# A change to a kernel

A Trainium2 kernel in Tile for eight cores. Each change is traced through the code before it is run; then its result is given, and at the end why.

## The inputs

From the reference program:

~~~python
D_MODEL = 2048
BATCH = 1
SEQ = 256
DEPTH = 2
GRID_W = 64
CTX_LEN = 256
MIX_WIDTH = D_MODEL
A_HEAD_DIM = 128
A_WIDTH = D_MODEL // 2
A_HEADS = A_WIDTH // A_HEAD_DIM
B_HEADS = 4
B_VAL_WIDTH = D_MODEL // 2
B_VAL_DIM = B_VAL_WIDTH // B_HEADS
B_KEY_WIDTH = B_VAL_WIDTH // 2
B_KEY_DIM = B_KEY_WIDTH // B_HEADS
GATE_RANK = 16
GLA_GATE_TEMP = 16.0
C_HEAD_DIM = 128
C_HEADS = D_MODEL // (2 * C_HEAD_DIM)
C_VAL_DIM = 2 * C_HEAD_DIM
Q_BLOCK = 128
CHUNK = 32
ROPE_BASE = 10000.0
EPS = 1e-6
N_EVEN = (DEPTH + 1) // 2
N_ODD = DEPTH // 2
EVEN_IN_WIDTH = 4 * A_WIDTH + 2 * B_KEY_WIDTH + B_VAL_WIDTH + 2 * GATE_RANK + MIX_WIDTH
ODD_IN_WIDTH = 4 * MIX_WIDTH
kernel_name = "hybrid_hgrn2_gla_diffattn_dit"
_drawn_inputs = setup_float32
def setup_float32(seed: int = 0) -> dict:
    key = jax.random.key(0)
    ks = jax.random.split(key, 20)
    f32 = jnp.float32
    D = D_MODEL
    def nrm(k, shape, scale):
        return jax.random.normal(k, shape, f32) * scale
    return {
        "x": nrm(ks[0], (BATCH, SEQ, D), 1.0),
        "c": nrm(ks[1], (BATCH, D), 1.0),
        "ctx": nrm(ks[2], (BATCH, CTX_LEN, D), 1.0),
        "c_ctx": nrm(ks[3], (D,), 1.0),
        "norm_gain": 1.0 + nrm(ks[4], (DEPTH, D), 0.02),
        "w_ada": nrm(ks[5], (DEPTH, D, 3 * D), 0.5 * D ** -0.5),
        "b_ada": nrm(ks[6], (DEPTH, 3 * D), 0.02),
        "lb_logits": nrm(ks[7], (DEPTH + 1, A_WIDTH), 0.1),
        "w_in_even": nrm(ks[8], (N_EVEN, D, EVEN_IN_WIDTH), D ** -0.5),
        "w_a2": nrm(ks[9], (N_EVEN, 2, GATE_RANK, B_KEY_WIDTH), GATE_RANK ** -0.5),
        "b_a2": nrm(ks[10], (N_EVEN, 2, B_KEY_WIDTH), 0.1),
        "a_out_gain": 1.0 + nrm(ks[11], (N_EVEN, A_HEAD_DIM), 0.02),
        "b_out_gain": 1.0 + nrm(ks[12], (N_EVEN, B_VAL_DIM), 0.02),
        "w_out_even": nrm(ks[13], (N_EVEN, MIX_WIDTH, D), MIX_WIDTH ** -0.5),
        "w_in_odd": nrm(ks[14], (N_ODD, D, ODD_IN_WIDTH), D ** -0.5),
        "q_norm_gain": 1.0 + nrm(ks[15], (N_ODD, C_HEAD_DIM), 0.02),
        "k_norm_gain": 1.0 + nrm(ks[16], (N_ODD, C_HEAD_DIM), 0.02),
        "lambda_qk": nrm(ks[17], (N_ODD, 4, C_HEAD_DIM), 0.1),
        "c_out_gain": 1.0 + nrm(ks[18], (N_ODD, C_VAL_DIM), 0.02),
        "w_out_odd": nrm(ks[19], (N_ODD, MIX_WIDTH, D), MIX_WIDTH ** -0.5),
    }
def setup_float32(seed=0):
    import zlib
    import numpy as np
    out = dict(_drawn_inputs(seed))
    spreads = {}
    factors = {'norm_gain': 7.25,
     'lb_logits': 8.0,
     'b_a2': 8.0,
     'a_out_gain': 8.0,
     'b_out_gain': 8.0,
     'q_norm_gain': 8.0,
     'k_norm_gain': 8.0,
     'c_out_gain': 8.0}
    for name, (base, spread) in spreads.items():
        noise = np.random.default_rng([zlib.crc32(name.encode()), seed]).standard_normal(out[name].shape)
        drawn = base * np.exp(spread * noise) if base else spread * noise
        out[name] = __import__('jax').numpy.asarray(drawn.astype(out[name].dtype))
    for name, factor in factors.items():
        out[name] = (out[name] * factor).astype(out[name].dtype)
    return out
def setup_inputs():
    return {k: jnp.asarray(v).astype(jnp.bfloat16) for k, v in setup_float32(0).items()}
~~~

## The kernel

This version passes the check below. Parts that the changes do not touch are left out, as marked.

~~~python
import numpy as np
import concourse.bass as bass
import concourse.tile as tile
from concourse import mybir
BF = mybir.dt.bfloat16
F32 = mybir.dt.float32
U16 = mybir.dt.uint16
F16 = mybir.dt.float16
F32R = mybir.dt.float32r
AF = mybir.ActivationFunctionType
OP = mybir.AluOpType
AX = mybir.AxisListType
MS = bass.MemoryType
KT = 16
SEG = 256
EPS = 1e-6
LAM_INIT = 0.8 - 0.6 * float(np.exp(-0.3 * 1))
WMSG = 516
def input_shard_spec():
    c8 = ("core_a", "core_b", "hbm")
    return {
        "w_out_even": (None, None, c8),
        "w_out_odd": (None, None, c8),
        "w_a2": (None, None, None, ("core_a", "core_b")),
        "b_a2": (None, None, ("core_a", "core_b")),
        "lb_logits": (None, c8),
        "b_out_gain": (None, "hbm"),
    }
# ... lines 29 to 46 left out
    tab = np.concatenate([ident, ones, rot, cos, sin], axis=1).astype(np.float16)
    s = np.arange(128)[:, None]
    u = np.arange(128)[None, :]
    same = (s // 64) == (u // 64)
# ... lines 51 to 57 left out
def kernel(tc, ins, outs):
    nc = tc.nc
    GROUP = [list(range(8))]
# ... lines 61 to 68 left out
    with ExitStack() as st:
        def pool(name, bufs=1, space=None):
            kw = dict(name=name, bufs=bufs)
            if space is not None:
                kw["space"] = space
            return st.enter_context(tc.tile_pool(**kw))
# ... lines 75 to 78 left out
        ps_mm = pool("ps_mm", 3, MS.PSUM)
        ps_s = pool("ps_s", 1, MS.PSUM)
# ... lines 81 to 83 left out
        ET = mybir.EngineType
# ... lines 85 to 89 left out
        wa2 = const.tile([128, 256], BF, name="wa2")
        nc.vector.memset(wa2[:], 0.0)
        ba2 = const.tile([128, 256], BF, name="ba2")
        nc.vector.memset(ba2[:], 0.0)
        def load(out_, in_, after=None, depth=2):
            i = nc.sync.dma_start(out=out_, in_=in_)
            if after is not None:
                tc.add_manual_dep(i.ins, after.ins.name,
                                  mybir.DependencyInfo(mybir.DependencyClass.Sync, mybir.DependencyReason.DATA),
                                  reason="exchange first")
            if len(hist) >= depth:
                tc.add_manual_dep(i.ins, hist[-depth].ins.name,
                                  mybir.DependencyInfo(mybir.DependencyClass.Sync, mybir.DependencyReason.DATA),
                                  reason="queue depth")
            hist.append(i)
        xs = [big.tile([128, 2, 2048], BF, name=f"xs{s}", tag="b8", bufs=4) for s in range(2)]
        load(xs[0][:, 0], ins["ctx"][0, 0:128, :])
        vc = const.tile([32, 128], BF, name="vc")
        nc.sync.dma_start(out=vc[0:16, :], in_=ins["c"].rearrange("o (k p) -> (o k) p", p=128))
        nc.sync.dma_start(out=vc[16:32, :], in_=ins["c_ctx"].rearrange("(k p) -> k p", p=128))
        tab = const.tile([128, 128 * 3 + 512], F16, name="tab")
# ... lines 111 to 121 left out
        vr = const.tile([46, 128], BF, name="vr")
        def load_ada(l, sec, after=None):
            w = wp.tile([128, KT, 256], BF, name=f"wada{l}{sec}", tag="wada", bufs=3)
            load(w[:], wada_d[l][:, :, bass.ds(pid * 256 + sec * 2048, 256)], after)
            wada[l, sec] = w
        def load_x(s, t, depth=2):
            load(xs[s][:, t], ins["ctx" if s == 0 else "x"][0, t * 128:(t + 1) * 128, :], depth=depth)
        pair = {}
        def load_blk(slot, i, nm, off, parts=1, depth=2, after=None):
            if i == 0:
                pair[slot] = wp.tile([128, 2, KT, 128], BF, name="we_" + nm, tag="wblk", bufs=5)
            w = pair[slot]
            n = KT // parts
            for q in range(parts):
                load(w[:, i, q * n:q * n + n], win_d[:, q * n:q * n + n, bass.ds(off, 128)], after, depth)
            wb[nm] = w[:, i]
# ... lines 138 to 147 left out
        vr2 = const.tile([9, 128], BF, name="vr2")
        mask = const.tile([128, 512], U16, name="mask")
        wz = const.tile([128, KT, 32], BF, name="wz")
        pm = const.tile([128, 8], F32, name="pm")
        xown = const.tile([128, 4, 256], BF, name="xown")
        lq = const.tile([128, 4, 128], BF, name="lq")
        wo_e = wp.tile([128, KT, 256], BF, name="wo_e")
        def load_odd(nm, sec, after=None):
            w = wp.tile([128, KT, 256], BF, name=f"wo_{nm}", tag="wblk", bufs=5)
            load(w[:], wod_d[:, :, bass.ds(pid * 256 + sec * 2048, 256)], after)
            wb[nm] = w
# ... lines 159 to 173 left out
            def load_wa2(g):
                for d in range(2):
                    nc.sync.dma_start(out=wa2[32 * g + 16 * d:32 * g + 16 * d + 16, d * 128:d * 128 + 128], in_=ins["w_a2"][0, d])
# ... lines 177 to 196 left out
        def act(o, i, f, bias=None, scale=None, accum=None):
            kw = {}
            if bias is not None:
                kw["bias"] = bias
            if scale is not None:
                kw["scale"] = scale
            if accum is not None:
                kw["accum_out"] = accum
            return nc.scalar.activation(out=o, in_=i, func=f, **kw)
        def mm(o, l, r, a, b):
            return nc.tensor.matmul(o, lhsT=l, rhs=r, start=a, stop=b)
        def tt(o, a, b, op):
            return nc.vector.tensor_tensor(out=o, in0=a, in1=b, op=op)
        epsc = const.tile([128, 1], F32, name="epsc")
        nc.vector.memset(epsc[:], EPS)
        onec = const.tile([128, 1], F32, name="onec")
        nc.vector.memset(onec[:], 1.0)
        def rsq(o, i, n):
            act(o, i, AF.Ln, bias=epsc[:, 0:1], scale=1.0 / n)
            act(o, o, AF.Exp, scale=-0.5)
        def logsig(x, n):
            a = tmp.tile([128, n], F32, name="ls_a", tag="ls_a")
            act(a[:], x, AF.Abs)
            act(a[:], a[:], AF.Exp, scale=-1.0)
            act(a[:], a[:], AF.Ln, bias=1.0)
            ls = tmp.tile([128, n], F32, name="ls_o", tag="ls_o")
            nc.vector.scalar_tensor_tensor(out=ls[:], in0=x, scalar=0.0, in1=a[:], op0=OP.min, op1=OP.subtract)
            return ls
        def sig_a(x, n):
            a = tmp.tile([128, n], F32, name="ls_a", tag="ls_a")
            act(a[:], x, AF.Abs)
            act(a[:], a[:], AF.Exp, scale=-1.0)
            act(a[:], a[:], AF.Ln, bias=1.0)
            return a
        def sig_b(x, n, a):
            ls = tmp.tile([128, n], F32, name="ls_o", tag="ls_o")
            nc.vector.scalar_tensor_tensor(out=ls[:], in0=x, scalar=0.0, in1=a[:], op0=OP.min, op1=OP.subtract)
            act(ls[:], ls[:], AF.Exp)
            return ls
        def sig(x, n):
            ls = logsig(x, n)
            act(ls[:], ls[:], AF.Exp)
            return ls
        turn = [0]
        def allgather(every, mine):
            turn[0] += 1
            with tc.collective(replica_groups=GROUP, shared_outs=[every], sems=1, stream=turn[0] % 3) as cc:
                (recv,) = cc.sems
                inc = cc.remote_dma_broadcast_einops(every, mine, remote_sem=recv, repeat="R p f -> S p R f")
                cc.wait_inc(recv, inc, acquire=[every])
        def mmacc(o, wt, rhs, last=True):
            for kt in range(KT):
                mm(o, wt[:, kt, :], rhs[:, kt, :], kt == 0, last and kt == KT - 1)
        scm = {(h, q): const.tile([128, 2, 2, 128], F32R, name=f"scm{h}{q}") for h in range(2) for q in range(2)}
        kim = [const.tile([128, 2, SEG], F32R, name=f"kim{h}") for h in range(2)]
# ... lines 252 to 255 left out
        zsb = [const.tile([128, SEG], F16, name=f"zsb{q}") for q in range(2)]
        SH1 = const.tile([128, 16, 32], F16, name="SH1")
        nc.gpsimd.memset(SH1[:], 0.0)
        scb = const.tile([128, 32], F16, name="scb")
        def silu_c():
            pvc = ps_t.tile([128, 32], F32, name="pvc", tag="t")
            mm(pvc[:], vc[:], ident[0:32, 0:32], True, True)
            sgc = sig(pvc[:], 32)
            nc.vector.tensor_mul(scb[:], pvc[:], sgc[:])
        vt = const.tile([128, 46], F32, name="vt")
        identf = const.tile([128, 128], F32, name="identf")
        nc.gpsimd.tensor_copy(identf[:], ident)
        identr = const.tile([128, 128], F32R, name="identr")
        nc.gpsimd.tensor_copy(identr[:], ident)
        def ada_mm(l, sec, psv):
            for j in range(2):
                for kt in range(KT):
                    mm(psv[:, j, :], wada[l, sec][:, kt, j * 128:(j + 1) * 128], scb[:, kt::16], kt == 0, kt == KT - 1)
        def ada_sec(l, sec, out_, before=None, bank=None):
            pool_, tag = bank or (ps_mm, "mm")
            ps = pool_.tile([128, 2, 2], F32, name="adaps", tag=tag)
            ada_mm(l, sec, ps)
            if before is not None:
                before()
            b0 = l * 3 + sec
            return tt(out_, ps[:], vt[:, b0:b0 + 7:6].unsqueeze(2).broadcast_to([128, 2, 2]), OP.add)
        xnT = [big.tile([128, KT, SEG], F16, name=f"xnT{s}", tag="b8", bufs=4) for s in range(2)]
        xr, xn_ = {}, {}
        def prep_sq(t, split):
            xt = xs[t // 2][:, t % 2]
            junk = tmp.tile([128, 2048], BF, name="junk", tag="E") if t < 2 else xs[0][:, 3 - t]
            ss = tmp.tile([128, 2], F32, name="ss")
            r = tmp.tile([128, 1], F32, name="xr", bufs=4)
# ... lines 289 to 300 left out
        def prep_xn(t):
            xt = xs[t // 2][:, t % 2]
            xn = tmp.tile([128, 2048], F16, name="xn", tag="E")
            nc.vector.tensor_scalar(out=xn[:], in0=xt, scalar1=xr[t][:], scalar2=None, op0=OP.mult)
            xn_[t] = xn
        trp = {}
        def prep_tr(t, g):
            prep_trm(t, g)
            prep_trc(t, g)
        def prep_trm(t, g):
            xn = xn_[t]
            pool_, tag = (ps_u, "u") if t < 3 else ((ps_s, "s"), (ps_t, "t"))[g]
            pt = pool_.tile([128, 8, 128], F16, name="xps", tag=tag)
            for k in range(8):
                kt = g * 8 + k
                nc.tensor.transpose(pt[:, k, :], xn[:, kt * 128:(kt + 1) * 128], ident)
            trp[t, g] = pt
        def prep_trc(t, g):
            pt = trp[t, g]
            dst = xnT[t // 2][:, g * 8:g * 8 + 8, (t % 2) * 128:(t % 2 + 1) * 128]
            if g == 0:
                nc.vector.tensor_copy(dst, pt[:])
            else:
                nc.scalar.copy(dst, pt[:])
        def warm(n, src=tab, w=512, bank=None):
            pool_, tag = bank or (ps_s, "s")
            pw = pool_.tile([128, 512], F32, name="pw", tag=tag)
            for _ in range(n):
                mm(pw[:, 0:w], src[:, 0:128], src[:, 0:w], True, True)
        adam = const.tile([128, 2, 2, 2], F32, name="adam")
# ... lines 331 to 336 left out
        pv = ps_t.tile([128, 46], F32, name="pv", tag="t")
# ... lines 338 to 342 left out
        adae = const.tile([128, 8, 8], F32, name="adae")
# ... lines 344 to 346 left out
        G0 = const.tile([128, 8, 4], F32, name="G0")
# ... lines 348 to 351 left out
        def gain0():
            for c in range(2):
                nc.vector.scalar_tensor_tensor(out=G0[:, :, c::2], in0=ev[:, :, 1, c::2], scalar=1.0, in1=ng, op0=OP.add, op1=OP.mult)
        vt2 = const.tile([128, 9], F32, name="vt2")
        lbm = const.tile([128, 8], F32, name="lbm")
        lb = const.tile([128, 3], F32, name="lb")
# ... lines 358 to 360 left out
        def small2():
            pv2 = ps_t.tile([128, 9], F32, name="pv2", tag="t")
            mm(pv2[:], vr2[:], ident[0:9, 0:9], True, True)
            nc.vector.tensor_copy(vt2[:], pv2[:])
            nc.vector.tensor_reduce(out=lbm[:, 0:1], in_=vt2[:, 0:3], axis=AX.X, op=OP.max, negate=True)
            act(lbm[:, 1:4], vt2[:, 0:3], AF.Exp, bias=lbm[:, 0:1])
            nc.vector.tensor_reduce(out=lbm[:, 4:5], in_=lbm[:, 1:4], axis=AX.X, op=OP.add)
            nc.vector.reciprocal(lbm[:, 4:5], lbm[:, 4:5])
            nc.vector.tensor_mul(lb[:, 0:1], lbm[:, 1:2], lbm[:, 4:5])
            nc.vector.tensor_scalar(out=lb[:, 1:2], in0=lb[:, 0:1], scalar1=-1.0, scalar2=1.0, op0=OP.mult, op1=OP.add)
            nc.vector.tensor_scalar(out=lb[:, 2:3], in0=lb[:, 0:1], scalar1=-1.0, scalar2=None, op0=OP.add)
# ... lines 372 to 385 left out
        sh1m = const.tile([128, 6], F32, name="sh1m")
        Tst = {}
        carry = {}
        def decays(head, lf, scale, s):
            P = dec_P(lf)
            return dec_E(head, scale, *dec_D(head, P, s))
        def dec_P(lf):
            P = tmp.tile([128, 513], F32, name="P", tag="P")
            nc.vector.memset(P[:, 0:1], 0.0)
            nc.vector.tensor_tensor_scan(out=P[:, 1:513], data0=onec[:].broadcast_to([128, 512]), data1=lf, initial=0.0, op0=OP.mult, op1=OP.add)
            return P
        def dec_D(head, P, s):
            D = tmp.tile([128, 2, SEG], F32, name="D", tag="D", bufs=1)
# ... lines 399 to 403 left out
            dl = tmp.tile([128, 2, 4], F32, name="dl")
            M = P[:, 0:512].rearrange("p (d c j) -> p d c j", d=2, j=64)[:, :, :, 32]
            tt(dl[:, :, 0:3], M[:, :, 1:4], M[:, :, 0:3], OP.subtract)
            if s == 0:
                cr = tmp.tile([128, 2], F32, name="cr", tag=f"cr{head}")
# ... lines 409 to 418 left out
        def dec_E(head, scale, D, dl):
            Ed = tmp.tile([128, 2, 4], F32, name="Ed", tag=f"Ed{head}")
            act(Ed[:], dl[:], AF.Exp, scale=scale)
            E = tmp.tile([128, 4, SEG], F32, name="E", tag="E")
            act(E[:, 0::3, :], D[:], AF.Exp, scale=scale)
            act(E[:, 1:3, :], D[:], AF.Exp, scale=-scale)
            return E, Ed
        class Scan:
            def __init__(self, head, s):
                self.head, self.s = head, s
            def ph1(self, q, k):
                self.ph1q(q)
                self.ph1k(k)
            def ph1q(self, q, scale=None):
                self.qd = qd = tmp.tile([128, 2, SEG], F32R, name="qd", tag="qd")
                if scale is None:
                    tt(qd[:], q.broadcast_to([128, 2, SEG]), self.E[:, 0::2, :], OP.mult)
                else:
                    nc.vector.scalar_tensor_tensor(out=qd[:], in0=q.broadcast_to([128, 2, SEG]), scalar=scale, in1=self.E[:, 0::2, :],
                                                   op0=OP.mult, op1=OP.mult)
            def ph1k(self, k):
                self.ki = ki = tmp.tile([128, 2, SEG], F32R, name="ki", tag="ki")
                tt(ki[:], k, self.E[:, 1::2, :], OP.mult)
                if self.s == 0:
                    self.ph1b()
            def ph1b(self):
                head, ki = self.head, self.ki
                for d in range(2):
                    nc.gpsimd.tensor_copy(kim[head][:, d, :].rearrange("p (c h j) -> p h c j", c=4, h=2)[:, d],
                                   ki[:, d, :].rearrange("p (c h j) -> p h c j", c=4, h=2)[:, d])
            def ph2(self):
                qd, ki, head = self.qd, self.ki, self.head
                pk = ps_t.tile([128, 2, 2, 128], F32, name="pk", tag="t")
                for d in range(2):
                    for t in range(2):
                        mm(pk[:, d, t, :], ki[:, d, t * 128:t * 128 + 128], identr[:], True, True)
                pss = ps_s.tile([128, 2, 2, 128], F32, name="pss", tag="s")
                for d in range(2):
                    for t in range(2):
                        sl = slice(t * 128, t * 128 + 128)
                        for h in range(2):
                            kk = kim[head] if h == d else ki
                            mm(pss[:, d, t, :].rearrange("p (c h j) -> p h c j", c=2, h=2)[:, h], kk[:, d, sl],
                               qd[:, d, sl].rearrange("p (c h j) -> p h c j", c=2, h=2)[:, h], True, True)
                self.pk, self.pss = pk, pss
            def kt(self):
                self.kiT = tmp.tile([128, 2, 2, 128], F32R, name="kiT", tag="kiT", bufs=1)
                nc.scalar.copy(self.kiT[:], self.pk[:])
            def cp(self):
                head, pss = self.head, self.pss
                sc = scm[head, self.s]
                nc.vector.copy_predicated(out=sc[:].rearrange("p a b c -> p (a b c)"), mask=mask[:],
                                          data=pss[:].rearrange("p a b c -> p (a b c)"))
            def ph3(self):
                head, v, kiT, Ed = self.head, self.v, self.kiT, self.Ed
                self.pu = pu = [ps_u.tile([128, 2, 2, 128], F32, name="pu", tag="u") for h in range(2)]
                for d in range(2):
                    for t in range(2):
                        for h in range(2):
                            pr = slice(h * 64, h * 64 + 64)
                            mm(pu[h][:, d, t], kiT[pr, d, t, :], v[pr, t, :], True, True)
            def chain(self):
                head, pu, Ed = self.head, self.pu, self.Ed
                self.S = S = {}
                for i in range(4):
                    for d in range(2):
                        c = i if d == 0 else 3 - i
                        U = pu[c % 2][:, d, c // 2, :]
                        prev = Tst.get((head, d))
                        T = tmp.tile([128, 128], F32, name="T", tag=f"T{head}{d}")
                        if prev is None:
                            nc.vector.tensor_copy(T[:], U)
                        else:
# ... lines 492 to 496 left out
                            Sb = tmp.tile([128, 128], F32R, name="Sb", tag=f"Sb{d}", bufs=4)
# ... lines 498 to 502 left out
                            if not (self.s == 1 and i == 3):
                                nc.vector.scalar_tensor_tensor(out=T[:], in0=prev[:], scalar=e, in1=U, op0=OP.mult, op1=OP.add)
                        Tst[head, d] = T
            def ph4(self):
                head, v, qd, S, sc = self.head, self.v, self.qd, self.S, scm[self.head, self.s]
                self.po = po = (ps_mm if (head, self.s) == (1, 0) else ps_o).tile([128, SEG], F32, name="po", tag="mm" if (head, self.s) == (1, 0) else "o")
                for t in range(2):
                    sl = slice(t * 128, t * 128 + 128)
                    todo = [(v[:, t, :], sc[:, d, t, :], sl) for d in range(2)]
                    for c in (2 * t, 2 * t + 1):
                        for d in range(2):
                            if (d, c) in S:
                                cs = slice(c * 64, c * 64 + 64)
                                todo.append((S[d, c][:], qd[:, d, cs], cs))
                    for i, (l, r, o) in enumerate(todo):
                        mm(po[:, o], l, r, i == 0, i == len(todo) - 1)
            def sqr(self):
                self.sq = sq = tmp.tile([128, SEG], BF, name="sq", tag="sqs")
                act(sq[:], self.po[:], AF.Square)
            def ph5n(self):
                self.pn = pn = ps_t.tile([128, SEG], F32, name="psN", tag="t")
                mm(pn[:], ones, self.sq[:], True, True)
            def ph5r(self):
                self.rA = rA = tmp.tile([128, SEG], F32, name="rA", tag="rA", bufs=1)
                rsq(rA[:], self.pn[:], 128.0)
            def ph5o(self):
                self.on = on = tmp.tile([128, SEG], F32, name="on", tag=f"on{self.head}")
                tt(on[:], self.po[:], self.rA[:], OP.mult)
            def ph5(self):
                head, po, sq = self.head, self.po, self.sq
                self.on = on = tmp.tile([128, SEG], F32, name="on", tag=f"on{head}")
                pn = ps_t.tile([128, 2], F32, name="psN", tag="t")
                for t in range(2):
                    mm(pn[:, t:t + 1], sq[:, t * 128:t * 128 + 128], ones[:, 0:1], True, True)
                w = 6 if self.s == 0 else 2
                ssm = sh1m if self.s == 0 else const.tile([128, 2], F32, name="ssm1")
                nc.vector.tensor_copy(ssm[:, 0:2], pn[:])
                self.sse_ = sse = const.tile([128, 8, w], F32, name=f"sse{self.s}")
                if self.s == 0:
                    allgather(sse[:], ssm[:])
                else:
                    og[0] = big.tile([128, 8, 512], F16, name="og0", tag="b8", bufs=4)
                    turn[0] += 1
                    with tc.collective(replica_groups=GROUP, shared_outs=[sse[:], og[0][:]], sems=2, stream=turn[0] % 3) as cc:
                        one = cc.remote_dma_broadcast_einops(sse[:], ssm[:], remote_sem=cc.sems[0], repeat="R p f -> S p R f")
                        two = cc.remote_dma_broadcast_einops(og[0][:], omsg[0][:, 0:512], remote_sem=cc.sems[1], repeat="R p f -> S p R f")
                        cc.wait_inc(cc.sems[0], one, acquire=[sse[:]])
                        cc.wait_inc(cc.sems[1], two, acquire=[og[0][:]])
                self.sse = sse[:, :, 0:2]
                nc.vector.tensor_copy(on[:], po[:])
            def ph6(self):
                if self.s == 0:
                    nc.vector.tensor_copy(SH1[:, :, 0:2].rearrange("p (r j) c -> p r j c", j=2), self.sse_[:, :, 2:6].rearrange("p r (j c) -> p r j c", j=2))
        sc_ = {(h, s): Scan(h, s) for h in range(2) for s in range(2)}
        hT = [None, None]
        def vproj(s, nm):
            return vcopy(vmm(s, nm))
        def vmm(s, nm):
            pv_ = ps_mm.tile([128, 2, 128], F32, name="psV", tag="mm")
            for t in range(2):
                for kt in range(KT):
                    mm(pv_[:, t, :], hT[s][:, kt, t * 128:t * 128 + 128], wb[nm][:, kt, :], kt == 0, kt == KT - 1)
            return pv_
        def vcopy(pv_):
            v = tmp.tile([128, 2, 128], F32R, name="v", tag="v", bufs=4)
            nc.scalar.copy(v[:], pv_[:])
            return v
        def projFF(s):
            X = sc_[0, s]
            X.psA = ps_mm.tile([128, 512], F32, name="psA", tag="mm")
            mmacc(X.psA[:, 0:256], wb["ff"], hT[s])
        def lat_a():
# ... lines 575 to 577 left out
            s2 = tmp.tile([128, 2], F32, name="ss")
            r2 = tmp.tile([128, 1], F32, name="xr", bufs=4)
            act(junk[:, 0:n], xt[:, 0:n], AF.Square, accum=s2[:, 0:1])
            nc.vector.scalar_tensor_tensor(out=junk[:, n:], in0=xt[:, n:], scalar=1.0, in1=xt[:, n:],
                                           op0=OP.mult, op1=OP.mult, accum_out=s2[:, 1:2])
            nc.vector.tensor_scalar(out=s2[:, 1:2], in0=s2[:, 1:2], scalar1=1.0 / 2048.0, scalar2=EPS, op0=OP.mult, op1=OP.add)
            prep_trc(1, 1)
            act(r2[:], s2[:, 0:1], AF.Ln, bias=s2[:, 1:2], scale=1.0 / 2048.0)
# ... lines 586 to 589 left out
            ss = tmp.tile([128, 2], F32, name="ss")
            r = tmp.tile([128, 1], F32, name="xr", bufs=4)
# ... lines 592 to 594 left out
            gain0()
            nc.vector.tensor_scalar(out=ss[:, 1:2], in0=ss[:, 1:2], scalar1=1.0 / 2048.0, scalar2=EPS, op0=OP.mult, op1=OP.add)
            prep_xn(2)
            act(r[:], ss[:, 0:1], AF.Ln, bias=ss[:, 1:2], scale=1.0 / 2048.0)
# ... lines 599 to 617 left out
        def projFB(s):
            psA = sc_[0, s].psA
            mmacc(psA[:, 256:512], wb["fb"], hT[s])
        def chainA(s):
            X = sc_[0, s]
# ... lines 623 to 626 left out
            lfA = tmp.tile([128, 512], F32, name="lfA", tag="D", bufs=1)
            act(lfA[:], sgA[:], AF.Ln, scale=omlb, bias=lb_)
            kA = tmp.tile([128, 2, SEG], F32, name="kA", tag=("kA", "qkB")[s], bufs=1)
            nc.vector.tensor_scalar(out=kA[:].rearrange("p a b -> p (a b)"), in0=sgA[:], scalar1=lbm1, scalar2=omlb,
                                    op0=OP.mult, op1=OP.add)
            X.E, X.Ed = decays(0, lfA[:], 1.0, s)
            X.kA = kA
        def projA2(s):
            X = sc_[0, s]
            psQ = ps_mm.tile([128, 256], F32, name="psQ", tag="mm")
            mmacc(psQ[:], wb["q"], hT[s])
            sg = sig(psQ[:], 256)
            qA = tmp.tile([128, SEG], F32, name="qA", tag="qA", bufs=1)
            nc.vector.tensor_mul(qA[:], psQ[:], sg[:])
            X.ph1(qA[:].unsqueeze(1), X.kA[:])
        def projA3(s):
            sc_[0, s].v = vproj(s, "ai")
        def zproj(s):
            psz = ps_mm.tile([128, 256], F32, name="psz", tag="mm")
            for i in range(4):
                for g in range(4):
                    mm(psz[32 * g:32 * g + 32, :], wz[:, 4 * i + g, :], hT[s][:, 4 * i + g, :], i == 0, i == 3)
            nc.vector.tensor_copy(zsb[s][:], psz[:])
        qkx = []
        qkm = tmp.tile([128, 2, SEG], F16, name="qkm", tag="omsg")
        def projQK(s):
            ps = ps_mm.tile([128, 256], F32, name="psK", tag="mm")
            mmacc(ps[:], wb["bqk"], hT[s])
            nc.scalar.copy(qkm[:, s], ps[:])
            if s == 1:
                qkx.append(big.tile([128, 8, 512], F16, name="qkx", tag="b8", bufs=4))
                allgather(qkx[0][:], qkm[:].rearrange("p a b -> p (a b)"))
        def psB_(s):
            psB = ps_mm.tile([128, 512], F32, name="psB", tag="mm")
            for d in range(2):
                mm(psB[:, d * 256:d * 256 + 256], wa2[:, d * 128:d * 128 + 128], zsb[s][:], True, False)
                mm(psB[:, d * 256:d * 256 + 256], ba2[:, d * 128:d * 128 + 128], ones[:, 0:1].broadcast_to([128, 256]), False, True)
            sc_[1, s].psB = psB
        def lsa(s):
            X = sc_[1, s]
            X.a = sig_a(X.psB[:], 512)
        def lsb(s):
            X = sc_[1, s]
            ls = tmp.tile([128, 512], F32, name="ls_o", tag="ls_o")
            nc.vector.scalar_tensor_tensor(out=ls[:], in0=X.psB[:], scalar=0.0, in1=X.a[:], op0=OP.min, op1=OP.subtract)
            X.ls = ls
        def lsP(s):
            X = sc_[1, s]
            X.P = dec_P(X.ls[:])
        def dD(s):
            X = sc_[1, s]
            X.D = dec_D(1, X.P, s)
        def dE(s):
            X = sc_[1, s]
            X.E, X.Ed = dec_E(1, 1.0 / 16.0, *X.D)
        def qk_at(i, s):
            return qkx[0][:, bass.ds((pidv // 2) * 2 + i, 1), s * 256:s * 256 + 256]
        def projBk(s):
            sc_[1, s].ph1k(qk_at(1, s).broadcast_to([128, 2, SEG]))
        def projBq(s):
            sc_[1, s].ph1q(qk_at(0, s), 128.0 ** -0.5)
        gts = {}
        def gproj(s, hd, defer=False):
            ps = ps_mm.tile([128, 256], F32, name="psG", tag="mm")
            mmacc(ps[:], wb["gA" if hd == 0 else "gB"], hT[s])
            if defer:
                return ps
            gact(s, hd, ps)
        fq = []
        fps = {}
        def queue_v(s):
            def one(t, kt):
                if (t, kt) == (0, 0):
                    fps["v", s] = ps_mm.tile([128, 2, 128], F32, name="psV", tag="mm")
                mm(fps["v", s][:, t, :], hT[s][:, kt, t * 128:t * 128 + 128], wb["bv"][:, kt, :], kt == 0, kt == KT - 1)
            def two(t, kt):
                one(t, kt)
                one(t, kt + 1)
            for t in range(2):
                for kt in range(0, KT, 2):
                    fq.append(lambda t=t, kt=kt: two(t, kt))
        def queue_g(s, hd):
            def one(kt):
                if kt == 0:
                    fps[s, hd] = ps_mm.tile([128, 256], F32, name="psG", tag="mm")
                mm(fps[s, hd][:], wb["gA" if hd == 0 else "gB"][:, kt, :], hT[s][:, kt, :], kt == 0, kt == KT - 1)
            for kt in range(KT):
                fq.append(lambda kt=kt: one(kt))
        def fill(n):
            for _ in range(n):
                fq.pop(0)()
        def gsig(ps):
            return sig_b(ps[:], 256, sig_a(ps[:], 256))
        def gact(s, hd, ps, sgg=None):
            if sgg is None:
                sgg = sig(ps[:], 256)
            g = tmp.tile([128, SEG], F32, name="gts", tag=f"gts{hd}")
            nc.vector.scalar_tensor_tensor(out=g[:], in0=ps[:], scalar=gains[hd], in1=sgg[:], op0=OP.mult, op1=OP.mult)
            gts[s, hd] = g
        omsg, og = {}, {}
        SCALE = 128.0 ** -0.5
        fsm = {}
        def fin_a(s):
            X = sc_[1, s]
            w = tmp.tile([128, 8, 2], F32, name="ssw")
            tt(w[:], X.sse, pm[:].unsqueeze(2).broadcast_to([128, 8, 2]), OP.mult)
            sm = tmp.tile([128, 2], F32, name="sm")
            nc.vector.tensor_reduce(out=sm[:], in_=w[:].rearrange("p r t -> p t r"), axis=AX.X, op=OP.add)
            rs = tmp.tile([128, 2], F32R, name="smr")
            act(sm[:], sm[:], AF.Ln, bias=epsc[:, 0:1], scale=1.0 / 256.0)
            act(rs[:], sm[:], AF.Exp, scale=-0.5)
            fsm[s] = rs
        fpb = {}
        def fin_m(s):
            sm = fsm[s]
            fpb[s] = pb = ps_s.tile([128, SEG], F32, name="prb", tag="s")
            for t in range(2):
                mm(pb[:, t * 128:t * 128 + 128], sm[:, t:t + 1].broadcast_to([128, 128]), identr[:], True, True)
        def fin(s):
            msg, sm, X = omsg[s], fsm[s], sc_[1, s]
            pb = fpb[s]
            tt(msg[:, 256:512], X.on[:], pb[:], OP.mult)
        def send_og(s):
            msg = omsg[s]
            og[s] = big.tile([128, 8, 512], F16, name=f"og{s}", tag="b8", bufs=4)
            allgather(og[s][:], msg[:, 0:512])
        def gmul(s, hd):
            X = sc_[hd, s]
            if hd == 0:
                omsg[s] = tmp.tile([128, WMSG], F16, name="omsg", tag="omsg")
                nc.gpsimd.tensor_tensor(out=omsg[s][:, 0:256], in0=X.on[:], in1=gts[s, 0][:], op=OP.mult)
            else:
                tt(X.on[:], X.on[:], gts[s, 1][:], OP.mult)
        xoT = const.tile([128, 2, 512], BF, name="xoT")
        XP = []
        def own_x():
            for j in range(2):
                pt = ps_u.tile([128, 4, 128], F32, name="xops", tag="u")
                for t in range(4):
                    mm(pt[:, t, :], xown[:, t, j * 128:j * 128 + 128], ident, True, True)
                XP.append(pt)
        def own_x_cp():
            for j in range(2):
                nc.scalar.copy(xoT[:, j], XP[j][:].rearrange("p a b -> p (a b)"))
        x1T = const.tile([128, 2, 512], F32, name="x1T")
        G1 = const.tile([128, 2, 2], F32, name="G1")
        gate0 = const.tile([128, 2, 2], F32, name="gate0")
        gate1 = const.tile([128, 2, 2], F32R, name="gate1")
        def ada1():
            ada_sec(1, 0, sh1m[:, 2:6].rearrange("p (a b) -> p a b", a=2))
        def scale1():
            ada_sec(1, 1, G1[:])
            nc.vector.scalar_tensor_tensor(out=G1[:], in0=G1[:], scalar=1.0, in1=vt[:, 44:46].unsqueeze(2).broadcast_to([128, 2, 2]),
                                           op0=OP.add, op1=OP.mult)
        yg, eo, x1_done = {}, {}, {}
        def even_out(s, js=(0, 1), hook=None, at=0):
            cond = 1 - s
            o = og[s]
            ts = slice(s * 256, s * 256 + 256)
            if s not in eo:
                msg = tmp.tile([128, WMSG], F16, name="ymsg", tag="omsg")
                sq = tmp.tile([128, 2, SEG], BF, name="sq1", tag="on0")
                eo[s] = (msg, sq)
            msg, sq = eo[s]
            for j in js:
                px = ps_mm.tile([128, SEG], F32, name="px", tag="mm")
                for kt in range(KT):
                    if kt == at and hook is not None:
                        hook()
                        hook = None
                    off = (kt // 8) * 256
                    mm(px[:], wo_e[:, kt, j * 128:j * 128 + 128], o[:, kt % 8, off:off + 256], kt == 0, kt == KT - 1)
                x1_done[s, j] = nc.vector.scalar_tensor_tensor(out=x1T[:, j, ts], in0=px[:], scalar=gate0[:, j, cond:cond + 1],
                                               in1=xoT[:, j, ts], op0=OP.mult, op1=OP.add)
                act(sq[:, j], x1T[:, j, ts], AF.Square)
                nc.vector.tensor_scalar(out=msg[:, j * 256:j * 256 + 256], in0=x1T[:, j, ts], scalar1=G1[:, j, cond:cond + 1],
                                        scalar2=None, op0=OP.mult)
        def send_y(s):
            msg, sq = eo[s]
            pn = ps_s.tile([128, 2], F32, name="pn", tag="s")
            for t in range(2):
                for j in range(2):
                    mm(pn[:, t:t + 1], sq[:, j, t * 128:t * 128 + 128], ones[:, 0:1], j == 0, j == 1)
            nc.vector.tensor_scalar(out=msg[:, 512:514], in0=pn[:], scalar1=1.0 / 2048.0, scalar2=None, op0=OP.mult)
            sent = nc.vector.scalar_tensor_tensor(out=msg[:, 514:516], in0=pn[:], scalar=1.0 / 2048.0, in1=msg[:, 512:514],
                                                  op0=OP.mult, op1=OP.subtract)
            yg[s] = big.tile([128, 8, WMSG], F16, name=f"yg{s}", tag="b8", bufs=4)
            allgather(yg[s][:], msg[:])
            return sent
        class Yv:
            def __init__(self, g):
                self.g = g
            def __getitem__(self, key):
                p, kt, sl = key
                lo = (kt % 2) * 256 + (sl.start or 0)
                hi = (kt % 2) * 256 + (sl.stop if sl.stop is not None else 256)
                return self.g[p, kt // 2, lo:hi]
        brow = {}
        def bias(nm, bank=None):
            pool_, tag = bank or (ps_mm, "mm")
            pb = pool_.tile([128, 256], F32, name="pbias", tag=tag)
            for i in range(4):
                for g in range(4):
                    mm(pb[32 * g:32 * g + 32, :], SH1[:, 4 * i + g, :], wb[nm][:, 4 * i + g, :], i == 0, i == 3)
            b = const.tile([128, 256], F16, name=f"brow_{nm}")
            nc.scalar.copy(b[:], pb[:])
            brow[nm] = b
        rcol, rrow, erow, rbc = {}, {}, {}, {}
        RI = {}
        rcr = const.tile([128, 2], F32R, name="rcr")
        def rms1_pre(s):
            ri = tmp.tile([128, 2, 128], F32R, name="rinv", tag="gts0")
            nc.vector.memset(ri[:].bitcast(F32), 0.0)
            RI[s] = ri
        def rms1(s):
            rms1_a(s)
            rms1_b(s)
        def rms1_a(s):
            cond = 1 - s
            ri = RI[s]
            sm = tmp.tile([128, 2], F32, name="sm2")
            nc.vector.tensor_reduce(out=sm[:], in_=yg[s][:, :, 512:516].rearrange("p r (h t) -> p t h r", h=2), axis=AX.XY, op=OP.add)
            ln = tmp.tile([128, 2], F32, name="ln2")
            act(ln[:], sm[:], AF.Ln, bias=epsc[:, 0:1])
            rcol[s] = const.tile([128, 2], F32, name=f"rcol{s}")
            act(rcol[s][:], ln[:], AF.Exp, scale=-0.5)
            if s == 1:
                act(rcr[:], ln[:], AF.Exp, scale=-0.5)
            act(ri[:, :, cond::32], ln[:].unsqueeze(2).broadcast_to([128, 2, 4]), AF.Exp, scale=0.5)
        def rms1_b(s):
            ri = RI[s]
            pr = ps_t.tile([128, 256], F32, name="prr", tag="t")
            for t in range(2):
                mm(pr[:, t * 128:t * 128 + 128], ri[:, t, :], identr[:], True, True)
            rrow[s] = const.tile([128, 256], F16, name=f"rrow{s}")
            nc.vector.tensor_copy(rrow[s][:], pr[:])
            erow[s] = const.tile([128, 256], BF, name=f"erow{s}")
            act(erow[s][:], pr[:], AF.Square, scale=float((32 * EPS) ** 0.5))
        qgs = const.tile([128, 1], F32, name="qgs")
        kT = tmp.tile([128, 2, 512], F16, name="kT", tag="kiT", bufs=1)
        qT = const.tile([128, 2, SEG], F16, name="qT")
        vv = tmp.tile([128, 4, 256], F16, name="vv", tag="qkB", bufs=1)
        def proj_T(s, nm, j, hooks={}):
            h = Yv(yg[s])
            pk = ps_mm.tile([128, SEG], F32, name="pkk", tag="mm")
            for kt in range(KT):
                if kt in hooks:
                    hooks[kt]()
                mm(pk[:], wb[nm][:, kt, j * 128:j * 128 + 128], h[:, kt, :], kt == 0, False)
            mm(pk[:], brow[nm][:, j * 128:j * 128 + 128], rrow[s][:], False, True)
            return pk
        class Norm:
            def __init__(self, s, ps, gn, dst, rope):
                self.s, self.ps, self.gn, self.dst, self.rope = s, ps, gn, dst, rope
                self.sq = tmp.tile([128, SEG], BF, name="sqh", tag="on1")
                act(self.sq[:], ps[:], AF.Square)
            def a(self):
                pn = ps_u.tile([128, 256], F32, name="pnh", tag="u")
                mm(pn[:], ones, self.sq[:], True, False)
                mm(pn[:], ones, erow[self.s][:], False, True)
                r = tmp.tile([128, 256], F32, name="rh", tag="ls_o")
                act(r[:], pn[:], AF.Ln, scale=1.0 / 128.0)
                act(r[:], r[:], AF.Exp, scale=-0.5)
                self.kn = self.dst if not self.rope else tmp.tile([128, SEG], F16, name="kn", tag="gts1")[:]
                nc.vector.scalar_tensor_tensor(out=self.kn, in0=self.ps[:], scalar=self.gn, in1=r[:], op0=OP.mult, op1=OP.mult)
            def b(self):
                kn = self.kn
                pr = ps_u.tile([128, SEG], F32, name="pr", tag="u")
                mm(pr[:], rot, kn, True, True)
                t1 = tmp.tile([128, SEG], F32, name="t1", tag="P")
                nc.gpsimd.tensor_tensor(out=t1[:], in0=kn, in1=cosT, op=OP.mult)
                t2 = tmp.tile([128, SEG], F32, name="t2", tag="ls_a")
                tt(t2[:], pr[:], sinT, OP.mult)
                tt(self.dst, t1[:], t2[:], OP.add)
        def odd_v(s, t, hooks={}):
            h = Yv(yg[s])
            if True:
                pv2 = ps_mm.tile([128, 256], F32, name="pvv", tag="mm")
                for kt in range(KT):
                    if kt in hooks:
                        hooks[kt]()
                    mm(pv2[:], h[:, kt, t * 128:t * 128 + 128], wb["v"][:, kt, :], kt == 0, False)
                mm(pv2[:], rrow[s][:, t * 128:t * 128 + 128], brow["v"][:], False, True)
                act(vv[:, 2 * s + t, :], pv2[:], AF.Copy, scale=rcol[s][:, t:t + 1])
        x1n = tmp.tile([128, 2, 256], F32, name="x1n", tag="D", bufs=1)
        g1b = tmp.tile([128, 256], F32, name="g1b", tag="on0")
        nlam = const.tile([128, 1], F32, name="nlam")
        cgain = const.tile([128, 2], F32, name="cgain")
        def lam_gain():
            nc.vector.tensor_scalar(out=qgs[:], in0=qg, scalar1=SCALE, scalar2=None, op0=OP.mult)
            lp = tmp.tile([128, 2, 128], F32, name="lp", tag="ls_a")
            tt(lp[:], lq[:, 0::2, :], lq[:, 1::2, :], OP.mult)
            ld = const.tile([128, 4], F32, name="ld")
            nc.vector.tensor_reduce(out=ld[:, 0:2], in_=lp[:], axis=AX.X, op=OP.add)
            act(ld[:, 0:2], ld[:, 0:2], AF.Exp)
            tt(ld[:, 2:3], ld[:, 1:2], ld[:, 0:1], OP.subtract)
            nc.vector.tensor_scalar(out=nlam[:], in0=ld[:, 2:3], scalar1=-LAM_INIT, scalar2=None, op0=OP.add)
            nc.vector.tensor_scalar(out=cgain[:], in0=vt2[:, 7:9], scalar1=1.0 - LAM_INIT, scalar2=None, op0=OP.mult)
        P1 = []
        def resid_mm():
            p1 = ps_mm.tile([128, 2, 256], F32, name="p1", tag="mm")
            for t in range(2):
                for j in range(2):
                    nc.tensor.transpose(p1[:, t, j * 128:j * 128 + 128], x1T[:, j, 256 + t * 128:256 + t * 128 + 128], identf[:])
            P1.append(p1)
        def resid_cp():
            nc.vector.tensor_copy(x1n[:], P1[0][:])
        def gate_row():
            pgb = ps_s.tile([128, 256], F32, name="pgb", tag="s")
            for j in range(2):
                mm(pgb[:, j * 128:j * 128 + 128], gate1[:, j, 0:1].broadcast_to([128, 128]), identr[:], True, True)
            nc.scalar.copy(g1b[:], pgb[:])
        lat_a()
# ... lines 940 to 1011 left out
        scale1()
# ... lines 1013 to 1017 left out
        fill(4)
# ... lines 1019 to 1050 left out
        nc.vector.scalar_tensor_tensor(out=onG[:], in0=fps[1, 1][:], scalar=gains[1], in1=onG[:], op0=OP.mult, op1=OP.mult)
        ada_sec(0, 2, gate0[:], None, (ps_t, "t"))
        sB1 = sig_b(fps[1, 1][:], 256, sB1)
        tt(onG[:], onG[:], sB1[:], OP.mult)
        own_x_cp()
        bias("k", (ps_o, "o"))
        fin_m(1)
        fin(1)
        send_og(1)
        lam_gain()
# ... lines 1061 to 1071 left out
        wo_o = wp.tile([128, KT, 256], BF, name="wo_o", tag="wada", bufs=3)
# ... lines 1073 to 1080 left out
        SM = {}
        PS = {}
        def scores(t):
            tq = slice(t * 128, t * 128 + 128)
            for n in range(2):
                pool_, tag = ((ps_u, "u"), (ps_u, "u"), (ps_s, "s"), (ps_t, "t"))[2 * t + n]
                ps = pool_.tile([128, 512], F32, name="psc", tag=tag)
                mm(ps[:], qT[:, n, tq], kT[:, n, :], True, True)
                PS[t, n] = ps
        def smax(t, n):
            nmx = tmp.tile([128, 1], F32, name="nmx", bufs=4)
            nc.vector.tensor_reduce(out=nmx[:], in_=PS[t, n][:], axis=AX.X, op=OP.max, negate=True)
            e = tmp.tile([128, 512], F16, name="e", tag=("qd", "ki")[n])
            sm = tmp.tile([128, 1], F32, name="sme", bufs=4)
            act(e[:], PS[t, n][:], AF.Exp, bias=nmx[:], accum=sm[:])
            SM[t, n] = (e, sm)
        def sdiag(t, n):
            e, sm = SM[t, n]
            rs = tmp.tile([128, 1], F32, name="rs", bufs=4)
            nc.vector.reciprocal(rs[:], sm[:])
            dg = tmp.tile([128, 128], F16, name="dgq", tag=f"dgq{n}")
            if n == 0:
                nc.vector.tensor_scalar(out=dg[:], in0=ident, scalar1=rs[:], scalar2=None, op0=OP.mult)
            else:
                nc.vector.tensor_scalar(out=dg[:], in0=ident, scalar1=rs[:], scalar2=nlam[:], op0=OP.mult, op1=OP.mult)
            SM[t, n] = (e, dg)
        ag, AT, DT = {}, {}, {}
        def diff_T(t):
            pd = ps_mm.tile([128, 4, 128], F32, name="pd", tag="mm")
            for kt in range(4):
                for n in range(2):
                    e, dg = SM[t, n]
                    mm(pd[:, kt, :], e[:, kt * 128:kt * 128 + 128], dg[:], n == 0, n == 1)
            dT = tmp.tile([128, 4, 128], F16, name="dT", tag="v", bufs=4)
            if t == 0:
                nc.vector.tensor_copy(dT[:], pd[:])
            else:
                nc.scalar.copy(dT[:], pd[:])
            DT[t] = dT
        def attend(t):
            dT = DT[t]
            po = ps_u.tile([128, 2, 128], F32, name="poo", tag="u")
            for j in range(2):
                for kt in range(4):
                    mm(po[:, j, :], vv[:, kt, j * 128:j * 128 + 128], dT[:, kt, :], kt == 0, kt == 3)
            sq = tmp.tile([128, 2, 128], BF, name="sqo", tag="sqs")
            act(sq[:], po[:], AF.Square)
            pog = tmp.tile([128, 2, 128], F32, name="pog", tag="on1")
            tt(pog[:], po[:], gc[:, :, t * 128:t * 128 + 128], OP.mult)
            AT[t] = (pog, sq)
        def attend_b(t):
            pog, sq = AT[t]
            pn = ps_o.tile([128, 128], F32, name="pno", tag="o")
            for j in range(2):
                mm(pn[:], ones, sq[:, j, :], j == 0, j == 1)
            r = tmp.tile([128, 128], F32, name="ro")
            rsq(r[:], pn[:], 256.0)
            msg = tmp.tile([128, 2, 128], F16, name="amsg", tag="amsg")
            tt(msg[:], pog[:], r[:].unsqueeze(1).broadcast_to([128, 2, 128]), OP.mult)
            cc = agc[0]
            if t == 0:
                for j in range(2):
                    aginc.append(cc.remote_dma_broadcast_einops(ag0[j][:], msg[:, j], remote_sem=cc.sems[j], repeat="R p f -> S p R f"))
            else:
                aginc.append(cc.remote_dma_broadcast_einops(ag1[:], msg[:].rearrange("p a b -> p (a b)"), remote_sem=cc.sems[2],
                                                            repeat="R p f -> S p R f"))
                for j in range(2):
# ... lines 1148 to 1151 left out
        gt = tmp.tile([128, 2, SEG], F32, name="gt", tag="E")
        gls = tmp.tile([128, 2, SEG], F32, name="gls", tag="E")
        def gate_pre(j):
            tt(gt[:, j], pg[j][:], rb1[:], OP.mult)
            act(gls[:, j], gt[:, j], AF.Abs)
            act(gls[:, j], gls[:, j], AF.Exp, scale=-1.0)
        def gate_mid(j):
            act(gls[:, j], gls[:, j], AF.Ln, bias=1.0)
        def gate_post(j):
            nc.vector.scalar_tensor_tensor(out=gls[:, j], in0=gt[:, j], scalar=0.0, in1=gls[:, j], op0=OP.min, op1=OP.subtract)
            act(gls[:, j], gls[:, j], AF.Exp)
            nc.gpsimd.tensor_tensor(out=gc[:, j], in0=gc[:, j], in1=gls[:, j], op=OP.mult)
        def gate_gain(j):
            nc.gpsimd.tensor_scalar(out=gc[:, j], in0=gt[:, j], scalar1=cgain[:, j:j + 1], scalar2=None, op0=OP.mult)
        gc = tmp.tile([128, 2, SEG], F32, name="gc", tag="kA", bufs=1)
        prb = ps_t.tile([128, 256], F32, name="prb1", tag="t")
        for t in range(2):
            mm(prb[:, t * 128:t * 128 + 128], rcr[:, t:t + 1].broadcast_to([128, 128]), identr[:], True, True)
        rb1 = tmp.tile([128, 256], F32, name="rb1", tag="rA", bufs=1)
        nc.scalar.copy(rb1[:], prb[:])
# ... lines 1172 to 1184 left out
        def start_soft():
            scores(0)
            scores(1)
            smax(0, 0)
            smax(0, 1)
            smax(1, 0)
            sdiag(0, 0)
            smax(1, 1)
            sdiag(0, 1)
        odd_v(1, 0, {2: start_soft})
        gate_mid(1)
        def d0():
            sdiag(1, 0)
            sdiag(1, 1)
            diff_T(0)
            gate_post(1)
# ... lines 1201 to 1204 left out
        ag0 = [big.tile([128, 8, 128], F16, name=f"ag0{j}", tag="b8", bufs=4) for j in range(2)]
        ag1 = big.tile([128, 8, 256], F16, name="ag1", tag="b8", bufs=4)
        agc, aginc = [], []
        turn[0] += 1
        with tc.collective(replica_groups=GROUP, shared_outs=[ag0[0][:], ag0[1][:], ag1[:]], sems=3, stream=turn[0] % 3) as cc:
            agc.append(cc)
            attend_b(0)
            warm(1)
            resid_cp()
            attend_b(1)
        ada_sec(1, 2, gate1[:])
        warm(3)
        gate_row()
        fg = [big.tile([128, 8, 256], BF, name=f"fg{t}", tag="b8", bufs=4) for t in range(2)]
        turn[0] += 1
        with tc.collective(replica_groups=GROUP, shared_outs=[fg[0][:], fg[1][:]], sems=3, stream=turn[0] % 3) as cc:
            parts, incs = [], []
            def part(t, sl, fm):
                parts.append(fg[t][:, :, sl])
                incs.append(cc.remote_dma_broadcast_einops(parts[-1], fm[:, sl], remote_sem=cc.sems[len(incs)],
                                                           repeat="R p f -> S p R f"))
            for t in range(2):
                fm = tmp.tile([128, 256], BF, name="fm", tag="fm")
                for j in range(2):
                    cs = slice(j * 128, j * 128 + 128)
                    pf = ps_mm.tile([128, 128], F32, name="pf", tag="mm")
# ... lines 1231 to 1233 left out
                    tf = tmp.tile([128, 128], F32, name="tf", tag="ro")
                    tt(tf[:], pf[:], g1b[:, cs], OP.mult)
                    tt(fm[:, cs], tf[:], x1n[:, t, cs], OP.add)
                    if t == 1:
                        part(t, cs, fm)
# ... lines 1239 to 1245 left out
~~~

## The check

Each version is built for the chip and then run in the instruction-level simulator with its race detector on. The run must end, and the outputs must be finite and agree with the reference within bounds. A version can fail by a data race, a semaphore race, a deadlock, NaN or inf, wrong values, a read of memory that it has not written, or a refusal by the build. The simulator fills memory that was never written with NaN and refuses most reads of bytes that still belong to an earlier tile. Tile gives a tile its slot at its first write; tiles of one tag take their slots in the order in which the code first writes them, while other ready work may be reordered; a deadlock over slots is found when the kernel is built.

## Change 1, to the kernel above

~~~diff
--- before.py
+++ after.py
@@ -774,8 +774,13 @@
         gate1 = const.tile([128, 2, 2], F32R, name="gate1")
         def ada1():
             ada_sec(1, 0, sh1m[:, 2:6].rearrange("p (a b) -> p a b", a=2))
+        S1 = []
+        def scale1_mm():
+            ps = ps_s.tile([128, 2, 2], F32, name="adaps", tag="s")
+            ada_mm(1, 1, ps)
+            S1.append(ps)
         def scale1():
-            ada_sec(1, 1, G1[:])
+            tt(G1[:], S1[0][:], vt[:, 4:11:6].unsqueeze(2).broadcast_to([128, 2, 2]), OP.add)
             nc.vector.scalar_tensor_tensor(out=G1[:], in0=G1[:], scalar=1.0, in1=vt[:, 44:46].unsqueeze(2).broadcast_to([128, 2, 2]),
                                            op0=OP.add, op1=OP.mult)
         yg, eo, x1_done = {}, {}, {}
@@ -1009,12 +1014,13 @@
         A1.ph5r()
         A1.ph5o()
         fill(8)
-        scale1()
+        scale1_mm()
         B0.ph4()
         B0.sqr()
         sA0 = sig_a(fps[0, 0][:], 256)
         fill(4)
         B0.ph5()
+        scale1()
         fill(4)
         sB0 = sig_a(fps[0, 1][:], 256)
         B1.ph2()
@@ -1054,9 +1060,11 @@
         tt(onG[:], onG[:], sB1[:], OP.mult)
         own_x_cp()
         bias("k", (ps_o, "o"))
+        warm(5, tab, 256, (ps_mm, "mm"))
         fin_m(1)
         fin(1)
         send_og(1)
+        warm(5, tab, 256, (ps_mm, "mm"))
         lam_gain()
         rms1_pre(0)
         even_out(0)
~~~

### Trace

1. Hunk by hunk.
 - Hunk 1 adds the list `S1` and `scale1_mm`, which takes a `[128, 2, 2]` F32 tile in `ps_s`, tag `"s"` (1 slot), and runs `ada_mm(1, 1, ps)`. `scale1` now reads `S1[0]` and `vt[:, 4:11:6]` instead of calling `ada_sec(1, 1, ...)` on `ps_mm`.
 - Hunk 2 calls `scale1_mm()` where `scale1()` stood and `scale1()` after `B0.ph5()`.
 - Hunk 3 adds `warm(5, tab, 256, (ps_mm, "mm"))` before `fin_m(1)` and again after `send_og(1)`.

2. Is the bias slice the same? `ada_sec` computes `b0 = l * 3 + sec` = 1*3+1 = 4 and reads `vt[:, b0:b0 + 7:6]`, that is 4:11:6, columns 4 and 10. The new literal gives the same two columns, inside `vt`'s 46. Unsqueezed and broadcast to `[128, 2, 2]`, it matches `S1[0]` and `G1`. The `tt` has one PSUM input, within VectorE's limit of one PSUM tensor input.

3. Are all of `S1[0]`'s bytes written? `ada_mm` runs j = 0, 1. Each opens at kt 0 with start and closes at kt 15, into `psv[:, j, :]`, two columns over 128 partitions. Four columns are written and four read. The start of j = 1 clears the bank's written bits, but j = 0 has already ended its sum and the data stay, as the Trainium skill's PSUM page states. The values equal the old ones.

4. Can the single `"s"` slot lock up?
 - Before it: `B0.ph4` directly follows `scale1_mm` and reads the `sc` filled by `cp`, so `B0.cp` stands above `scale1_mm` and B0's `pss` can be released. `A1.ph5r` likewise comes after A1's `cp`.
 - While held: `B0.ph4` uses `ps_mm` (head 1, s 0), `sqr` uses none, `fill` uses `ps_mm`, `ph5` uses `ps_t`. None asks for `"s"`.
 - After it: `scale1()` reads the tile, then `fill(4)`, `sB0`, and `B1.ph2` writes `pss` in `"s"`. The only reader stands before the next claimant, so the release needs nothing from `B1.ph2`. That circle does not exist.

5. Does the VectorE `tt` wait on anything later? It needs the 32 matmuls, `vt`, and in queue order the copies of `B0.ph5`. Those need `pn` and `po`, both issued earlier on TensorE. `ph5` at s = 0 sends `sh1m`, whose columns 2:6 come from `ada1`, not `G1`. Moving `scale1` past the allgather takes no input from it.

6. Is `G1` ready for its reader? The printed reader is `even_out`, `scalar1=G1[:, j, cond:cond + 1]`, called well after `B1.ph2`. Tile places the dependency from the two writes. In `scale1`, the in-place `scalar_tensor_tensor` still follows the `tt`.

7. Does losing a `ps_mm` tile upset the three `"mm"` slots? After `fill(8)` psG 0,0 is complete and psG 0,1 is half done: only 4+4 entries follow before `sig_a(fps[0, 1])`, out of 16. So two slots are held, and the third previously served `adaps`, then B0's `po`. Now `po` takes it directly. Demand falls by one tile, and `po` still frees at `ph5`'s copy.

8. `wada[1, 1]` keeps its reading position in program order, and `wo_o`, later under tag `"wada"`, comes after it. No load changed.

9. The warm calls: `pw` is `[128, 512]` F32, exactly one 2 KiB bank. Each of five matmuls uses `tab[:, 0:128]` and `tab[:, 0:256]`, F16, inside 896 columns, into `pw[:, 0:256]`, start and stop set. `tab` has long been loaded, since `ident` comes from it. Nobody reads `pw`, so unwritten columns 256:512 cannot leak.

10. Can `pw` obtain an `"mm"` slot? The last readers of `fps[1, 1]` are `onG`, `sig_b` and, through `sB1`, the lines above the first warm. The old code's next printed `"mm"` claimant is `px` in `even_out(0)`; between it and the first warm, `fin_m`, `fin`, `send_og`, `lam_gain` and `rms1_pre` release no `"mm"` tile, so a slot was already obtainable there. `pw` is released after its own five writes, leaving that slot for the second `pw` and then `px`.

11. PSUM conflict: a slot passes from ScalarE or VectorE readers to TensorE only through the release, which depends on all accessors. Two live tiles never share a bank. `px` starts with `kt == 0`, so bits left by `pw` do not matter. Lines 1019 to 1050 are left out; nothing rests on them beyond the calls above.

12. Weighing: no fault survived. The riskiest new access is `S1[0]`, held in the only `"s"` slot across `B0.ph4` to `B0.ph5`; `scale1()` standing before `B1.ph2()` closes it. The forecast is a pass.

Verdict before the run: it passes the check (chance of passing: 92 in 100).

### Result

The version passed the check.

## Why change 1 passed

A near version deadlocked:

~~~text
concourse.bass_interp.DeadlockException: Deadlock detected!
Tile po_1298 (needed by I-1299, InstMatmult from kernel.py::207) is waiting for a slot of tag 'mm' of pool 'ps_mm' (bufs=3); all of that tag's slots are held by adaps_1265, psG_1168, psG_1256.
If the tiles on a line above must be live at the same time, raise bufs= for their tag or give some of them another tag.
Core 0, ins I-1300, InstMatmult from kernel.py::207 deadlocked waiting for instruction I-1299, InstMatmult from kernel.py::207 to start in instruction I-1300
Core 0, ins I-1301, InstMatmult from kernel.py::207 deadlocked waiting for instruction I-1300, InstMatmult from kernel.py::207 to start in instruction I-1301
[cut]
~~~

From that version to this one:

~~~diff
--- before.py
+++ after.py
@@ -777,5 +777,5 @@
         S1 = []
         def scale1_mm():
-            ps = ps_mm.tile([128, 2, 2], F32, name="adaps", tag="mm")
+            ps = ps_s.tile([128, 2, 2], F32, name="adaps", tag="s")
             ada_mm(1, 1, ps)
             S1.append(ps)
@@ -1061,7 +1061,9 @@
         own_x_cp()
         bias("k", (ps_o, "o"))
+        warm(5, tab, 256, (ps_mm, "mm"))
         fin_m(1)
         fin(1)
         send_og(1)
+        warm(5, tab, 256, (ps_mm, "mm"))
         lam_gain()
         rms1_pre(0)
~~~

The risky spot is the stretch from `scale1_mm()` to `scale1()`. The `adaps` tile now stays live there, because its reader, the `tt` into `G1`, runs only after `B0.ph5()`. Inside that stretch `B0.ph4()` needs a bank of `ps_mm`, tag `"mm"`, for `po` (head 1, s 0), and two of the three `"mm"` slots already hold `psG` tiles, the queued gate projections.

In the near version `adaps` took the third slot. The message says so: `po_1298` waits while "all of that tag's slots are held by adaps_1265, psG_1168, psG_1256". The line that would release `adaps`, `scale1()`, stands after `B0.ph5()`, which reads `po` through `nc.vector.tensor_copy(on[:], po[:])`. So the wait closes on itself.

The line `ps = ps_s.tile([128, 2, 2], F32, name="adaps", tag="s")` prevents this: `"mm"` keeps one slot for `po`. The single `"s"` slot is safe because no printed line between the two calls claims it, and `scale1()` stands before `B1.ph2()`, whose `pss` is the next `"s"` claimant. In the original kernel `ada_sec` also used `"mm"`, but read its tile at once, before `po`.

The deciding rule, that a tile waits while other tiles hold all the slots of its tag and that tiles of one tag are first written in code order, comes from the message and the check's text.

On a chip. No chip run of this version is shown, and a pass in the simulator leaves that open.

The trace in hindsight. The forecast was right. Step 7 decided it for `"mm"` and step 4 for `"s"`; the message confirms the two held `psG` tiles. The count in step 7 holds: 4+4 of the 16 entries follow before `sig_a(fps[0, 1])` reads the complete projection, so `psG` 0,1 is half done after `fill(8)` and already holds its slot. The result settles the doubts on both warm calls and both slots. Steps 4 and 7 infer what the omitted lines do, the calls of `cp` and the filling of `fq`; the message bears out step 7, and the pass agrees with step 4.

To carry over. When a matmul result is split from its reader, list every tile claimed between the two and count the slots of the tag it holds meanwhile; where no other slot of that tag is free, as with the single `"s"` slot, also check that the reader stands before the next claimant of that tag.
